# A change to a kernel

A Trainium2 kernel in raw Bass. Each change is traced through the code before it is run; then its result is given, and at the end why.

## The inputs

From the reference program:

~~~python
D_MODEL = 1024
BATCH = 1
SEQ = 256
DEPTH = 2
N_HEADS = 8
HEAD_DIM = 64
V_HEAD_DIM = 2 * HEAD_DIM
ATTN_QK_W = N_HEADS * 2 * HEAD_DIM
ATTN_V_W = N_HEADS * V_HEAD_DIM
Q_BLOCK = 128
CONV_W = 1024
CONV_K = 3
NUM_BUCKETS = 32
MAX_DISTANCE = 128
FF_DENSE = 2816
N_EXPERTS = 8
TOP_K = 2
FF_EXPERT = 3584
RMS_EPS = 1e-6
IN_W = 2 * ATTN_QK_W + ATTN_V_W + 3 * CONV_W + 2 * D_MODEL
N_DENSE_LAYERS = (DEPTH + 1) // 2
N_MOE_LAYERS = DEPTH // 2
kernel_name = "hybrid_diffattn_shortconv_moe_trunk"
_drawn_inputs = setup_inputs
def setup_inputs(seed: int = 0) -> dict:
    key = jax.random.key(seed)
    ks = jax.random.split(key, 17)
    f32 = jnp.float32
    nrm = lambda k, shape, s: (jax.random.normal(k, shape, f32) * s)
    x = jax.random.normal(ks[0], (BATCH, SEQ, D_MODEL), f32)
    rel_bias = nrm(ks[1], (NUM_BUCKETS, N_HEADS), 0.5)
    mix_norm_g = 1.0 + nrm(ks[2], (DEPTH, D_MODEL), 0.02)
    w_in = nrm(ks[3], (DEPTH, D_MODEL, IN_W), D_MODEL ** -0.5)
    lam_qk = nrm(ks[4], (DEPTH, 4, HEAD_DIM), 0.1)
    subln_g = 1.0 + nrm(ks[5], (DEPTH, V_HEAD_DIM), 0.02)
    conv_w = nrm(ks[6], (DEPTH, CONV_K, CONV_W), CONV_K ** -0.5)
    w_o_attn = nrm(ks[7], (DEPTH, ATTN_V_W, D_MODEL), ATTN_V_W ** -0.5)
    w_o_conv = nrm(ks[8], (DEPTH, CONV_W, D_MODEL), CONV_W ** -0.5)
    w_o = nrm(ks[9], (DEPTH, D_MODEL, D_MODEL), D_MODEL ** -0.5)
    ffn_norm_g = 1.0 + nrm(ks[10], (DEPTH, D_MODEL), 0.02)
    dense_w_gate_up = nrm(ks[11], (N_DENSE_LAYERS, D_MODEL, 2 * FF_DENSE), D_MODEL ** -0.5)
    dense_w_down = nrm(ks[12], (N_DENSE_LAYERS, FF_DENSE, D_MODEL), FF_DENSE ** -0.5)
    router_w = nrm(ks[13], (N_MOE_LAYERS, D_MODEL, N_EXPERTS), D_MODEL ** -0.5)
    expert_w_gate_up = nrm(ks[14], (N_MOE_LAYERS, N_EXPERTS, D_MODEL, 2 * FF_EXPERT), D_MODEL ** -0.5)
    expert_w_down = nrm(ks[15], (N_MOE_LAYERS, N_EXPERTS, FF_EXPERT, D_MODEL), FF_EXPERT ** -0.5)
    final_norm_g = 1.0 + nrm(ks[16], (D_MODEL,), 0.02)
    return {"x": x, "rel_bias": rel_bias, "mix_norm_g": mix_norm_g, "w_in": w_in,
            "lam_qk": lam_qk, "subln_g": subln_g, "conv_w": conv_w,
            "w_o_attn": w_o_attn, "w_o_conv": w_o_conv, "w_o": w_o,
            "ffn_norm_g": ffn_norm_g, "dense_w_gate_up": dense_w_gate_up,
            "dense_w_down": dense_w_down, "router_w": router_w,
            "expert_w_gate_up": expert_w_gate_up, "expert_w_down": expert_w_down,
            "final_norm_g": final_norm_g}
def setup_inputs(seed=0):
    import zlib
    import numpy as np
    out = dict(_drawn_inputs(seed))
    spreads = {}
    factors = {}
    for name, (base, spread) in spreads.items():
        noise = np.random.default_rng([zlib.crc32(name.encode()), seed]).standard_normal(out[name].shape)
        drawn = base * np.exp(spread * noise) if base else spread * noise
        out[name] = __import__('jax').numpy.asarray(drawn.astype(out[name].dtype))
    for name, factor in factors.items():
        out[name] = (out[name] * factor).astype(out[name].dtype)
    return out
~~~

## The kernel

This version passes the check below. Parts that the changes do not touch are left out, as marked.

~~~python
import math
from contextlib import ExitStack
import concourse.bass as bass
from concourse import mybir
P = 128
F32 = mybir.dt.float32
F32R = mybir.dt.float32r
I32 = mybir.dt.int32
ALU = mybir.AluOpType
ACT = mybir.ActivationFunctionType
AX = mybir.AxisListType.X
D = 1024
SEQ = 256
TT = SEQ // P
KC = D // P
HEADS = 8
# ... lines 17 to 19 left out
DEPTH = 2
FF = 2816
FE = 3584
EXPERTS = 8
# ... lines 24 to 27 left out
FFW = 256
FSTEPS = FF // FFW
MSTEPS = FE // CHUNK
SLOTS = 3
COLS = EXPERTS + SLOTS + 1
LINE = 384
BIG = 1e30
MIX_HALVES = 44
DENSE_HALVES = 3 * FSTEPS
# ... lines 37 to 40 left out
MOE0 = 2 * MIX_HALVES + DENSE_HALVES
# ... lines 42 to 82 left out
def build(nc, x, rel_bias, mix_norm_g, w_in, lam_qk, subln_g, conv_w, w_o_attn, w_o_conv, w_o,
# ... lines 84 to 86 left out
    with ExitStack() as ctx:
        def sb(name, shape, dt=F32):
            return ctx.enter_context(nc.sbuf_tensor(name, shape, dt))
        def sem(name):
            return ctx.enter_context(nc.semaphore(name))
# ... lines 92 to 94 left out
        X = sb("X", [P, TT, D])
# ... lines 96 to 102 left out
        cT_hi = sb("cT_hi", [P, KC * SEQ], F32R)
# ... lines 104 to 113 left out
        bias = sb("bias", [P, HEADS, LINE])
# ... lines 115 to 122 stand in the diff
        gsub = sb("gsub", [P, DEPTH, P])
# ... lines 124 to 127 left out
        nmax = sb("nmax", [P, 4])
# ... lines 129 to 147 stand in the diff
            return buf[:, :].rearrange("p (k t) -> p k t", t=SEQ)
# ... lines 149 to 154 left out
        hrow, merged = tok_d(q_buf), tok_d(q_buf)
        qT, kT = k_tok(q_buf), k_tok(k_buf)
        v_rows, sig_attn, sig_conv = tok_d(v_buf), tok_d(k_buf), tok_d(v_buf)
        gain = yT[:, :]
# ... lines 159 to 162 left out
        pick_r = cT_hi[:, 1536:1792].rearrange("p (t j) -> p t j", t=TT)
        spread_r = cT_hi[:, 1792:2048].rearrange("p (t j) -> p t j", t=TT)
        pick = prob[:, 0, 0:256].rearrange("p (t j) -> p t j", t=TT)
        xg_hi, xg_lo = hT_hi[:, 0:D], hT_lo[:, 0:D]
        hr_hi, hr_lo = tok_d(aT_hi), tok_d(aT_lo)
        x_in, relb_in, bucket_in, lam_in, sub_in, conv_in, rtr_in, gain_in = (
            sem(n) for n in ("x_in", "relb_in", "bucket_in", "lam_in", "sub_in", "conv_in", "rtr_in", "gain_in"))
# ... lines 170 to 173 left out
        const_ready = sem("const_ready")
# ... lines 175 to 178 left out
        pool_step = sem("pool_step")
        x_new = sem("x_new")
        ss_ready, hrow_ready, norm_ps = sem("ss_ready"), sem("hrow_ready"), sem("norm_ps")
        hT_hi_ready, hT_lo_ready = sem("hT_hi_ready"), sem("hT_lo_ready")
# ... lines 183 to 189 left out
        sig_ready, mT_hi_ready, mT_lo_ready = sem("sig_ready"), sem("mT_hi_ready"), sem("mT_lo_ready")
        d_silu, d_rows, d_turn, d_hi, d_lo = sem("d_silu"), sem("d_rows"), sem("d_turn"), sem("d_hi"), sem("d_lo")
        rtr_hi_ready, rtr_lo_ready, hr_hi_ready, hr_lo_ready = (
# ... lines 193 to 202 stand in the diff
            if n >= RAW:
# ... lines 204 to 206 left out
        def split_hi(act, n, cyc=0):
            act.wait_ge(landed[n % RAW], 16 * (n // RAW + 1) + 16 * cyc)
            if n >= SPLIT:
                act.wait_ge(half_used, n - SPLIT + 1 + RAW * cyc)
            act.activation(w_hi[:, n % SPLIT, :], w_raw[:, n % RAW, :], ACT.Copy).then_inc(hi_ready, 1)
        def split_lo(dve, n, cyc=0):
            dve.wait_ge(hi_ready, n + 1 + RAW * cyc)
            dve.tensor_tensor(w_lo[:, n % SPLIT, :], w_raw[:, n % RAW, :], w_hi[:, n % SPLIT, :],
                              ALU.subtract).then_inc(lo_ready, 1)
# ... lines 216 to 277 left out
        block = ctx.enter_context(nc.Block())
# ... lines 279 to 345 left out
        def _(pool):
            pool.memset(ident[:, :], 0.0).then_inc(pool_step, 1)
            pool.memset(ones[:, :], 1.0).then_inc(pool_step, 1)
            pool.memset(uT[:, :, :], 0.0).then_inc(pool_step, 1)
            pool.wait_ge(pool_step, 3)
            pool.affine_select(out=ident[:, :], in_=ident[:, :], compare_op=ALU.not_equal, fill=1.0, base=0,
# ... lines 352 to 361 stand in the diff
                act.wait_ge(line_ps, h + 1)
                act.activation(bias[:, h, :], bank[4 + h % 4][:, 0:LINE], ACT.Copy).then_inc(line_sb, 1)
# ... lines 364 to 381 left out
            def next_gain(q, source):
                act.wait_ge(hrow_ready, 2 * q)
                act.wait_ge(cT_lo_ready, q + 1)
                act.dma_start(gain, source.partition_broadcast(P)).then_inc(gain_in, 16)
# ... lines 386 to 393 stand in the diff
                        next_gain(3, ffn_norm_g[1])
                        act.dma_start(rtr[:, :].rearrange("p (k e) -> p k e", e=EXPERTS),
                                      router_w[0].rearrange("(k p) e -> p k e", p=P)).then_inc(rtr_in, 16)
# ... lines 397 to 469 left out
            def dense():
# ... lines 471 to 482 left out
                with act.Fori(0, (FSTEPS - 1) // 2) as it:
                    for i in range(2):
# ... lines 485 to 489 left out
                        split_hi(act, n + 4, it)
                        act.wait_ge(half_used, n + 2 + RAW * it)
                        silu(m)
# ... lines 493 to 515 stand in the diff
                def silu(b, m):
                    act.wait_ge(e_rows, MSTEPS * b + m + 1)
                    act.activation(part[:, 0:CHUNK], bank[0][:, :], ACT.Silu).then_inc(e_silu, 1)
# ... lines 519 to 532 stand in the diff
                    act.wait_ge(spread_ps, b + 1)
                    act.activation(spread_r, bank[7][:, 0:SEQ].rearrange("p (t j) -> p t j", t=TT),
                                   ACT.Copy).then_inc(spread_ready, 1)
                    act.activation(gate[:, :], bank[7][:, SEQ:SEQ + 1], ACT.Copy).then_inc(spread_ready, 1)
                    with act.Fori(1, MSTEPS) as m:
# ... lines 538 to 542 left out
                        act.wait_ge(half_used, MOE0 + 8 + RAW * cm)
                        silu(b, m)
# ... lines 545 to 551 stand in the diff
            norm_hi(0)
# ... lines 553 to 561 left out
            norm_sums(3)
# ... lines 563 to 570 stand in the diff
                act.activation(part[:, :], X[:, t, :], ACT.Square, accum_out=ssq[:, t:t + 1]).then_inc(ss_ready, 1)
                act.wait_ge(ss_ready, 8 + t + 1)
        @block.vector
        def _(dve):
            count = [0]
            def chain(ins):
                count[0] += 1
                ins.then_inc(dve_step, 1)
                dve.wait_ge(dve_step, count[0])
# ... lines 580 to 599 stand in the diff
                    for g in range(2):
# ... lines 601 to 604 left out
            def mixer(layer):
                n0 = MIX0[layer]
                for s in range(MIX_HALVES + 1):
# ... lines 608 to 610 left out
                    for kind, i in jobs:
                        if kind == "scores":
                            for m in range(2):
# ... lines 614 to 616 left out
                                chain(dve.tensor_tensor(prob[:, m, :], bank[4 + m][:, 0:LINE], bias[:, i, :],
                                                        ALU.add))
# ... lines 619 to 626 stand in the diff
                        banks = [bank[2 * (u % 2) + t] for t in range(TT)]
# ... lines 628 to 658 left out
                    for kind, i in jobs:
# ... lines 660 to 667 left out
                        if kind == "scores":
# ... lines 669 to 680 left out
                            for t, c0, c1 in ((0, 0, P), (1, P, LINE)):
                                dve.scalar_tensor_tensor(out=wgt[:, c0:c1], in0=prob[:, 1, c0:c1],
                                                         scalar=recip[:, 2 * t + 1:2 * t + 2], in1=wgt[:, c0:c1],
                                                         op0=ALU.mult, op1=ALU.add).then_inc(wgt_ready, 1)
# ... lines 685 to 697 stand in the diff
                            dve.tensor_tensor(k_tok(aT_lo)[:, i, :], bank[6][:, 0:SEQ], k_tok(aT_hi)[:, i, :],
                                              ALU.subtract).then_inc(aT_lo_ready, 1)
                        if kind == "turn_u":
                            dve.wait_ge(uT_ready, 2 * (2 * layer + i) + 2)
                            for tap in (2, 1, 0):
                                for c in range(4):
                                    w = convT[:, layer, tap, 4 * i + c:4 * i + c + 1]
                                    src = uT[:, c, tap:tap + SEQ]
                                    if tap == 2:
                                        ins = dve.tensor_scalar(yTv[:, c, :], src, w, None, ALU.mult)
                                    else:
                                        ins = dve.scalar_tensor_tensor(out=yTv[:, c, :], in0=src, scalar=w,
# ... lines 710 to 730 left out
            def dense():
# ... lines 732 to 757 left out
                for t in range(TT):
                    for hf in range(2):
# ... lines 760 to 844 stand in the diff
                        dve.tensor_copy(dst, bank[b][:, :]).then_inc(xg_dve, 1)
                def take_y(b):
                    for hf in range(2):
                        dve.wait_ge(y_hi_ready, 2 * b + hf + 1)
                        dve.scalar_tensor_tensor(out=y_lo[:, CHUNK * hf:CHUNK * (hf + 1)], in0=bank[4 + hf][:, :],
                                                 scalar=gate[:, 0:1], in1=y_hi[:, CHUNK * hf:CHUNK * (hf + 1)],
                                                 op0=ALU.mult, op1=ALU.subtract).then_inc(y_lo_ready, 1)
# ... lines 852 to 858 stand in the diff
                    dve.wait_ge(e_silu, MSTEPS * b + m + 1)
                    dve.wait_ge(e_lo, MSTEPS * b + m + 1)
                    dve.tensor_tensor(rows[:, 0:CHUNK], bank[1][:, :], part[:, 0:CHUNK], ALU.mult).then_inc(e_rows, 1)
# ... lines 862 to 885 stand in the diff
                        cm = c + m - 1
                        split_lo(dve, MOE0 + 6, cm)
                        turn_lo(b, m - 1)
                        for i in range(7, 11):
                            split_lo(dve, MOE0 + i, cm)
                        gated(b, m)
# ... lines 892 to 897 stand in the diff
            chain(dve.memset(relb[NBUCKETS:64, :], -BIG))
# ... lines 899 to 936 left out
        def _(pe):
# ... lines 938 to 1033 left out
            def dense():
# ... lines 1035 to 1069 left out
                with pe.Fori(0, (FSTEPS - 1) // 2) as it:
                    for i in range(2):
                        m = 2 * it + 1 + i
                        gate_up(n0 + 2 + 3 * i, it)
                        down(n0 + 4 + 3 * i, it, m - 1)
# ... lines 1075 to 1084 stand in the diff
                                      lo[:, k, P * t:P * t + P], rtr_hi[:, e], rtr_lo[:, e], k == 0, k == KC - 1)
# ... lines 1086 to 1101 stand in the diff
                        for c in range(4):
                            for t in range(TT):
                                k = k0 + c
                                ins = pe.matmul(bank[b][:, P * c:P * c + P], src[:, t, P * k:P * k + P], pick_r[:, t, :],
                                                start=t == 0, stop=t == TT - 1)
                        ins.then_inc(gather_ps, 1)
# ... lines 1108 to 1121 left out
                def down(n, cyc, b, m):
                    pe.wait_ge(e_lo, MSTEPS * b + m + 2)
                    for i in range(2):
                        pe.wait_ge(lo_ready, n + i + 1 + RAW * cyc)
                        for j in range(2):
                            whi, wlo = half_parts(n + i, 2, j)
                            at = slice(P * (2 * i + j), P * (2 * i + j) + P)
                            for hf in range(2):
                                cols = slice(CHUNK * hf, CHUNK * (hf + 1))
                                ins = product(pe, bank[4 + hf][:, :], ffT_hi[:, at], ffT_lo[:, at],
                                              whi[:, cols], wlo[:, cols], False, False)
                        ins.then_inc(half_used, 1)
                def scatter(b, i):
                    t, hf = i // 2, i % 2
                    bk = (6, 7, 3, 6)[i]
                    if i == 3:
                        pe.wait_ge(x_add, 4 * b + 1)
                    cols = slice(CHUNK * hf, CHUNK * (hf + 1))
# ... lines 1140 to 1182 stand in the diff
                    scatter(blocks, i)
            pe.wait_ge(const_ready, 4)
# ... lines 1185 to 1222 left out
~~~

## The check

Each version is built for the chip and then run in the instruction-level simulator with its race detector on. The run must end, and the outputs must be finite and agree with the reference within bounds. A version can fail by a data race, a semaphore race, a deadlock, NaN or inf, wrong values, a read of memory that it has not written, or a refusal by the build. The simulator fills memory that was never written with NaN and refuses most reads of bytes that still belong to an earlier tile.

## Change 1, to the kernel above

~~~diff
--- before.py
+++ after.py
@@ -115,8 +115,7 @@
         ident = sb("ident", [P, P])
         before = sb("before", [P, P])
         ones = sb("ones", [P, P])
-        iota_j = sb("iota_j", [P, P])
-        iota_e = sb("iota_e", [P, EXPERTS])
+        iota_1 = sb("iota_1", [P, P])
         zero_r = sb("zero_r", [P, CHUNK], F32R)
         relb = sb("relb", [64, HEADS])
         relb_bc = sb("relb_bc", [64, P])
@@ -129,19 +128,35 @@
         psum_row = sb("psum_row", [P, 4])
         recip = sb("recip", [P, 4])
         ssq = sb("ssq", [P, 2])
-        nw = [sb(f"nw{i}", [P, 2]) for i in range(3)]
+        nw = [sb(f"nw{i}", [P, 2]) for i in range(2)]
         nwi = sb("nwi", [P, 2], I32)
         rtr = sb("rtr", [P, KC * EXPERTS])
         rtr_hi = sb("rtr_hi", [P, KC * EXPERTS], F32R)
         rtr_lo = sb("rtr_lo", [P, KC * EXPERTS], F32R)
-        rt = sb("rt", [P, 16, TT, EXPERTS])
-        rs = sb("rs", [P, 12, TT])
-        posb = sb("posb", [P, TT, COLS])
-        cwb = sb("cwb", [P, TT, COLS])
+        beats = sb("beats", [P, TT, EXPERTS, EXPERTS])
+        ties = sb("ties", [P, TT, EXPERTS, EXPERTS])
+        earlier = sb("earlier", [P, EXPERTS, EXPERTS])
+        rank = sb("rank", [P, TT, EXPERTS])
+        chosen = sb("chosen", [P, 2, TT, EXPERTS])
+        picked = sb("picked", [P, 2, TT, EXPERTS])
+        mask = sb("mask", [P, TT, EXPERTS])
+        first = sb("first", [P, TT, EXPERTS])
+        beyond = sb("beyond", [P, TT, EXPERTS])
+        top = sb("top", [P, 2, TT])
+        gap = sb("gap", [P, TT])
+        places = sb("places", [P, 3, EXPERTS])
+        over = sb("over", [P, EXPERTS])
+        count_a = sb("count_a", [P, EXPERTS])
+        count_b = sb("count_b", [P, EXPERTS])
+        slot_no = sb("slot_no", [P, SLOTS, EXPERTS])
+        slot_of = sb("slot_of", [P, SLOTS, EXPERTS])
+        src = sb("src", [P, 5, EXPERTS])
+        terms = sb("terms", [P, 5, SLOTS, EXPERTS])
+        found = sb("found", [P, 5, SLOTS])
+        seats = sb("seats", [P, 2 * TT, COLS])
+        seat = sb("seat", [P, 2 * TT])
         ctl = sb("ctl", [P, 4])
         ctl_i = sb("ctl_i", [P, 4], I32)
-        pcol = sb("pcol", [P, TT])
-        gcol = sb("gcol", [P, TT])
         gate = sb("gate", [P, 1])
         bank = [ctx.enter_context(nc.psum_tensor(f"bank{b}", [P, CHUNK], F32)) for b in range(8)]
         def k_tok(buf):
@@ -193,10 +208,13 @@
             sem("rtr_hi_ready"), sem("rtr_lo_ready"), sem("hr_hi_ready"), sem("hr_lo_ready"))
         logits_ps, gap_ready, gap_exp, mask_ready, place_ps = (
             sem("logits_ps"), sem("gap_ready"), sem("gap_exp"), sem("mask_ready"), sem("place_ps"))
+        rank_ready, places_out, first_ready, gates_ready = (
+            sem("rank_ready"), sem("places_out"), sem("first_ready"), sem("gates_ready"))
         route_ready, moe_init = sem("route_ready"), sem("moe_init")
         e_silu, e_rows, e_turn, e_hi, e_lo = sem("e_silu"), sem("e_rows"), sem("e_turn"), sem("e_hi"), sem("e_lo")
         y_hi_ready, y_lo_ready, scatter_ps, x_add = sem("y_hi_ready"), sem("y_lo_ready"), sem("scatter_ps"), sem("x_add")
-        pick_ready, spread_ps, spread_ready = sem("pick_ready"), sem("spread_ps"), sem("spread_ready")
+        pick_r_ready, pick_ready = sem("pick_r_ready"), sem("pick_ready")
+        spread_ps, spread_ready = sem("spread_ps"), sem("spread_ready")
         gather_ps, xg_act, xg_dve = sem("gather_ps"), sem("xg_act"), sem("xg_dve")
         col_ready, moe_step = sem("col_ready"), sem("moe_step")
         def load_half(sp, n, src, cyc=0):
@@ -352,10 +370,54 @@
                                pattern=[[-1, P]], channel_multiplier=1).then_inc(const_ready, 1)
             pool.affine_select(out=before[:, :], in_=ones[:, :], compare_op=ALU.is_gt, fill=0.0, base=0,
                                pattern=[[1, P]], channel_multiplier=-1).then_inc(const_ready, 1)
-            pool.iota(iota_j[:, :], pattern=[[1, P]], base=0, channel_multiplier=0,
+            pool.iota(iota_1[:, :], pattern=[[1, P]], base=1, channel_multiplier=0,
                       allow_small_or_imprecise_dtypes=True).then_inc(const_ready, 1)
-            pool.iota(iota_e[:, :], pattern=[[1, EXPERTS]], base=0, channel_multiplier=0,
-                      allow_small_or_imprecise_dtypes=True).then_inc(const_ready, 1)
+            pool.affine_select(out=earlier[:, :, :], in_=ones[:, 0:EXPERTS * EXPERTS].rearrange("p (e j) -> p e j", e=EXPERTS),
+                               compare_op=ALU.is_gt, fill=0.0, base=0,
+                               pattern=[[1, EXPERTS], [-1, EXPERTS]], channel_multiplier=0).then_inc(const_ready, 1)
+            count = [3]
+            def chain(ins):
+                count[0] += 1
+                ins.then_inc(pool_step, 1)
+                pool.wait_ge(pool_step, count[0])
+            for i in range(SLOTS):
+                chain(pool.memset(slot_no[:, i, :], float(i)))
+            chain(pool.iota(src[:, 0, :], pattern=[[1, EXPERTS]], base=0, channel_multiplier=0,
+                            allow_small_or_imprecise_dtypes=True))
+            chain(pool.memset(seats[:, :, EXPERTS:COLS], 0.0))
+            chain(pool.memset(ctl[:, :], 0.0))
+            for t in range(TT):
+                pool.wait_ge(hr_hi_ready, t + 1)
+                pool.tensor_tensor(hr_lo[:, t, :], hrow[:, t, :], hr_hi[:, t, :], ALU.subtract).then_inc(hr_lo_ready, 1)
+            pool.wait_ge(places_out, 1)
+            chain(pool.tensor_scalar(over[:, :], places[:, 2, :], float(P), None, ALU.is_gt))
+            a, b = over, count_a
+            for step in (1, 2, 4):
+                chain(pool.tensor_copy(b[:, 0:step], a[:, 0:step]))
+                chain(pool.tensor_tensor(b[:, step:EXPERTS], a[:, step:EXPERTS], a[:, 0:EXPERTS - step], ALU.add))
+                a, b = b, (count_b if b is count_a else count_a)
+            chain(pool.tensor_scalar(ctl[:, 0:1], a[:, EXPERTS - 1:EXPERTS], float(EXPERTS), None, ALU.add))
+            chain(pool.tensor_tensor(b[:, :], a[:, :], over[:, :], ALU.subtract))
+            chain(pool.tensor_tensor(slot_of[:, :, :], slot_no[:, :, :],
+                                     b[:, :].unsqueeze(1).to_broadcast([P, SLOTS, EXPERTS]), ALU.subtract))
+            chain(pool.tensor_scalar(slot_of[:, :, :], slot_of[:, :, :], 0.0, None, ALU.is_equal))
+            chain(pool.tensor_tensor(slot_of[:, :, :], slot_of[:, :, :],
+                                     over[:, :].unsqueeze(1).to_broadcast([P, SLOTS, EXPERTS]), ALU.mult))
+            pool.wait_ge(first_ready, 1)
+            chain(pool.tensor_tensor(beyond[:, :, :], mask[:, :, :], first[:, :, :], ALU.subtract))
+            chain(pool.tensor_scalar(src[:, 1:3, :], places[:, 0:2, :], float(P - 1), None, ALU.subtract))
+            chain(pool.tensor_tensor(src[:, 1:3, :], src[:, 1:3, :], beyond[:, :, :], ALU.mult))
+            pool.wait_ge(gates_ready, 1)
+            chain(pool.tensor_copy(src[:, 3:5, :], seats[:, TT:2 * TT, 0:EXPERTS]))
+            for i in range(SLOTS):
+                chain(pool.tensor_tensor(terms[:, :, i, :], src[:, :, :],
+                                         slot_of[:, i:i + 1, :].to_broadcast([P, 5, EXPERTS]), ALU.mult))
+            for n in (4, 2):
+                chain(pool.tensor_tensor(terms[:, :, :, 0:n], terms[:, :, :, 0:n], terms[:, :, :, n:2 * n], ALU.add))
+            chain(pool.tensor_tensor(found[:, :, :], terms[:, :, :, 0], terms[:, :, :, 1], ALU.add))
+            chain(pool.tensor_copy(seats[:, :, EXPERTS:EXPERTS + SLOTS], found[:, 1:5, :]))
+            chain(pool.tensor_copy(ctl[:, 1:1 + SLOTS], found[:, 0, :]))
+            pool.tensor_copy(ctl_i[:, :], ctl[:, :]).then_inc(route_ready, 1)
         @block.scalar
         def _(act):
             for h in range(HEADS):
@@ -386,8 +448,11 @@
             def mixer(layer):
                 n0 = MIX0[layer]
                 for s in range(MIX_HALVES + 1):
-                    if s < MIX_HALVES and (layer == 0 or s + 2 < MIX_HALVES):
+                    if s < MIX_HALVES:
                         split_hi(act, n0 + s + 2)
+                    if s == 38 and layer == 1:
+                        act.wait_ge(rtr_in, 16)
+                        act.activation(rtr_hi[:, :], rtr[:, :], ACT.Copy).then_inc(rtr_hi_ready, 1)
                     if s == 30 and layer == 0:
                         next_gain(1, ffn_norm_g[0])
                     if s == 30 and layer == 1:
@@ -493,23 +558,22 @@
                 turn_hi(FSTEPS - 1)
                 split_hi(act, n0 + DENSE_HALVES + 1)
             def experts():
-                act.wait_ge(rtr_in, 16)
-                act.activation(rtr_hi[:, :], rtr[:, :], ACT.Copy).then_inc(rtr_hi_ready, 1)
                 act.wait_ge(hrow_ready, 8)
                 for t in range(TT):
                     act.activation(hr_hi[:, t, :], hrow[:, t, :], ACT.Copy).then_inc(hr_hi_ready, 1)
+                split_hi(act, MOE0 + 2)
                 act.wait_ge(gap_ready, 1)
-                act.activation(rs[:, 4, :], rs[:, 3, :], ACT.Exp).then_inc(gap_exp, 1)
-                act.wait_ge(route_ready, 1)
-                blocks = act.value_load(ctl_i[0:1, 0:1], min_val=EXPERTS, max_val=EXPERTS + SLOTS)
+                act.activation(gap[:, :], gap[:, :], ACT.Exp).then_inc(gap_exp, 1)
+                act.wait_ge(place_ps, 1)
+                act.activation(places[:, :, :].rearrange("p a e -> p (a e)"), bank[5][:, 0:3 * EXPERTS],
+                               ACT.Copy).then_inc(places_out, 1)
                 def gathered(g):
                     for i, b, dst in ((0, 6, xg_hi[:, 0:CHUNK]), (2, 3, xg_lo[:, 0:CHUNK])):
                         act.wait_ge(gather_ps, 4 * g + i + 1)
                         act.activation(dst, bank[b][:, :], ACT.Copy).then_inc(xg_act, 1)
                 def take_y(b):
                     act.wait_ge(half_used, MOE0 + BLOCK_HALVES * b)
-                    act.wait_ge(scatter_ps, 4 * b + 1)
-                    act.wait_ge(spread_ready, 2 * b + 1)
+                    act.wait_ge(spread_ready, 2 * b)
                     for hf in range(2):
                         act.activation(y_hi[:, CHUNK * hf:CHUNK * (hf + 1)], bank[4 + hf][:, :], ACT.Copy,
                                        scale=gate[:, 0:1]).then_inc(y_hi_ready, 1)
@@ -519,14 +583,14 @@
                 def turn_hi(b, m):
                     act.wait_ge(e_turn, MSTEPS * b + m + 1)
                     act.activation(ffT_hi, bank[2][:, :], ACT.Copy).then_inc(e_hi, 1)
-                act.wait_ge(moe_init, 1)
-                gathered(0)
-                with act.Fori(0, blocks) as b:
+                def block(b, opening=False):
                     c = CYCLES * b
-                    split_hi(act, MOE0, c)
-                    split_hi(act, MOE0 + 1, c)
-                    take_y(b)
-                    for i in range(2, 6):
+                    if not opening:
+                        split_hi(act, MOE0, c)
+                        split_hi(act, MOE0 + 1, c)
+                        take_y(b)
+                        split_hi(act, MOE0 + 2, c)
+                    for i in range(3, 6):
                         split_hi(act, MOE0 + i, c)
                     act.wait_ge(half_used, MOE0 + 4 + BLOCK_HALVES * b)
                     silu(b, 0)
@@ -545,7 +609,18 @@
                         split_hi(act, MOE0 + 11, cm)
                     turn_hi(b, MSTEPS - 1)
                     gathered(b + 1)
+                act.wait_ge(moe_init, 1)
+                gathered(0)
+                block(0, opening=True)
+                with act.Fori(1, EXPERTS) as b:
+                    block(b)
+                act.wait_ge(route_ready, 1)
+                blocks = act.value_load(ctl_i[0:1, 0:1], min_val=EXPERTS, max_val=EXPERTS + SLOTS)
+                with act.If(blocks > EXPERTS):
+                    with act.Fori(EXPERTS, blocks) as b:
+                        block(b)
                 take_y(blocks)
+                return blocks
             norm_sums(0)
             split_hi(act, 0)
             split_hi(act, 1)
@@ -563,8 +638,7 @@
             norm_hi(3)
             act.wait_ge(hrow_ready, 8)
             act.dma_start(gain, final_norm_g.partition_broadcast(P)).then_inc(gain_in, 16)
-            experts()
-            blocks = act.value_load(ctl_i[0:1, 0:1], min_val=EXPERTS, max_val=EXPERTS + SLOTS)
+            blocks = experts()
             act.wait_ge(x_add, 4 * blocks + 4)
             act.wait_ge(e_rows, MSTEPS * EXPERTS)
             for t in range(TT):
@@ -580,20 +654,19 @@
             def rsqrt_of(sums, scale, n):
                 v, t, y = nw[0][:, 0:n], nw[1][:, 0:n], nwi[:, 0:n].bitcast(F32)
                 chain(dve.tensor_scalar(v, sums, scale, EPS, ALU.mult, ALU.add))
-                chain(dve.tensor_scalar(nwi[:, 0:n], v.bitcast(I32), 1, None, ALU.logical_shift_right))
-                chain(dve.tensor_scalar(nwi[:, 0:n], nwi[:, 0:n], -1.0, float(0x5F3759DF), ALU.mult, ALU.add))
+                chain(dve.tensor_scalar(nwi[:, 0:n], v.bitcast(I32), -0.5, float(0x5F3759DF), ALU.mult, ALU.add))
                 chain(dve.tensor_scalar(v, v, -0.5, None, ALU.mult))
                 for _ in range(3):
                     chain(dve.tensor_tensor(t, y, y, ALU.mult))
                     chain(dve.tensor_tensor(t, t, v, ALU.mult))
                     chain(dve.scalar_tensor_tensor(out=y, in0=t, scalar=1.5, in1=y, op0=ALU.add, op1=ALU.mult))
-                chain(dve.tensor_copy(nw[2][:, 0:n], y))
+                return y
             def norm_rows(q):
                 dve.wait_ge(ss_ready, 2 * q + 2)
-                rsqrt_of(ssq[:, 0:TT], 1.0 / D, TT)
+                y = rsqrt_of(ssq[:, 0:TT], 1.0 / D, TT)
                 dve.wait_ge(gain_in, 16 * (q + 1))
                 for t in range(TT):
-                    dve.scalar_tensor_tensor(out=hrow[:, t, :], in0=X[:, t, :], scalar=nw[2][:, t:t + 1], in1=gain,
+                    dve.scalar_tensor_tensor(out=hrow[:, t, :], in0=X[:, t, :], scalar=y[:, t:t + 1], in1=gain,
                                              op0=ALU.mult, op1=ALU.mult).then_inc(hrow_ready, 1)
             def norm_lo(q):
                 for t in range(TT):
@@ -619,8 +692,12 @@
                             chain(dve.tensor_reduce(nmax[:, 0:2], prob[:, :, 0:P], AX, ALU.max, negate=True))
                             dve.tensor_reduce(nmax[:, 2:4], prob[:, :, P:LINE], AX, ALU.max,
                                               negate=True).then_inc(biased, 1)
-                    if s < MIX_HALVES and (layer == 0 or s + 2 < MIX_HALVES):
+                    if s < MIX_HALVES:
                         split_lo(dve, n0 + s + 2)
+                    if s == 38 and layer == 1:
+                        dve.wait_ge(rtr_hi_ready, 1)
+                        dve.tensor_tensor(rtr_lo[:, :], rtr[:, :], rtr_hi[:, :],
+                                          ALU.subtract).then_inc(rtr_lo_ready, 1)
                     for u in range(UNITS):
                         if last_half(u) != s - 1:
                             continue
@@ -685,13 +762,13 @@
                             dve.wait_ge(wgt_ready, 2 * head + 2)
                         if kind == "values":
                             dve.wait_ge(o_ss, 2 * head + 2)
-                            rsqrt_of(ssq[:, 0:TT], 1.0 / P, TT)
+                            y = rsqrt_of(ssq[:, 0:TT], 1.0 / P, TT)
                             if head:
                                 pl, ph = (layer, i - 1) if i else (layer - 1, HEADS - 1)
                                 job_in_bank(dve, pl, ("turn_a", ph), 6)
                             for t in range(TT):
                                 dve.scalar_tensor_tensor(out=arow[:, t, :], in0=bank[7][:, P * t:P * t + P],
-                                                         scalar=nw[2][:, t:t + 1], in1=gsub[:, layer, :],
+                                                         scalar=y[:, t:t + 1], in1=gsub[:, layer, :],
                                                          op0=ALU.mult, op1=ALU.mult).then_inc(arow_ready, 1)
                         if kind == "turn_a":
                             dve.wait_ge(aT_hi_ready, head + 1)
@@ -760,85 +837,66 @@
                         dve.tensor_tensor(X[:, t, CHUNK * hf:CHUNK * (hf + 1)], X[:, t, CHUNK * hf:CHUNK * (hf + 1)],
                                           bank[4 + 2 * t + hf][:, :], ALU.add).then_inc(x_new, 1)
             def route():
-                def col(i, t):
-                    return rs[:, i, t:t + 1]
-                def first_max(src, i_max, i_eq, i_one):
-                    chain(dve.tensor_reduce(rs[:, i_max, :], src, AX, ALU.max))
+                logits = bank[4][:, 0:TT * EXPERTS].rearrange("p (t e) -> p t e", t=TT)
+                square = [P, TT, EXPERTS, EXPERTS]
+                dve.wait_ge(const_ready, 4)
+                dve.wait_ge(logits_ps, 1)
+                chain(dve.tensor_copy(rank[:, :, :], logits))
+                row, col = rank[:, :, :].unsqueeze(2).to_broadcast(square), rank[:, :, :].unsqueeze(3).to_broadcast(square)
+                dve.tensor_tensor(beats[:, :, :, :], row, col, ALU.is_gt).then_inc(rank_ready, 1)
+                dve.tensor_tensor(ties[:, :, :, :], row, col, ALU.is_equal).then_inc(rank_ready, 1)
+                dve.wait_ge(rank_ready, 2)
+                chain(dve.tensor_tensor(ties[:, :, :, :], ties[:, :, :, :],
+                                        earlier[:, :, :].unsqueeze(1).to_broadcast(square), ALU.mult))
+                chain(dve.tensor_tensor(beats[:, :, :, :], beats[:, :, :, :], ties[:, :, :, :], ALU.add))
+                chain(dve.tensor_reduce(rank[:, :, :], beats[:, :, :, :], AX, ALU.add))
+                dve.tensor_scalar(mask[:, :, :], rank[:, :, :], 2.0, None, ALU.is_lt).then_inc(mask_ready, 1)
+                for r in range(2):
+                    ins = dve.tensor_scalar(chosen[:, r, :, :], rank[:, :, :], float(r), None, ALU.is_equal)
+                    ins.then_inc(rank_ready, 1)
+                dve.wait_ge(rank_ready, 4)
+                both = [P, 2, TT, EXPERTS]
+                for r in range(2):
+                    ins = dve.tensor_tensor(picked[:, r, :, :], chosen[:, r, :, :], logits, ALU.mult)
+                    ins.then_inc(rank_ready, 1)
+                dve.wait_ge(rank_ready, 6)
+                chain(dve.tensor_reduce(top[:, :, :], picked[:, :, :, :], AX, ALU.add))
+                dve.tensor_tensor(gap[:, :], top[:, 1, :], top[:, 0, :], ALU.subtract).then_inc(gap_ready, 1)
+                dve.wait_ge(place_ps, 1)
+                place = bank[5][:, 0:TT * EXPERTS].rearrange("p (t e) -> p t e", t=TT)
+                dve.wait_ge(mask_ready, 1)
+                dve.scalar_tensor_tensor(out=first[:, :, :], in0=place, scalar=float(P), in1=mask[:, :, :],
+                                         op0=ALU.is_lt, op1=ALU.mult).then_inc(first_ready, 1)
+                dve.wait_ge(first_ready, 1)
+                chain(dve.scalar_tensor_tensor(out=seats[:, 0:TT, 0:EXPERTS], in0=place, scalar=1.0, in1=first[:, :, :],
+                                               op0=ALU.add, op1=ALU.mult))
+                for t in range(TT):
+                    dve.tensor_scalar(pick_r[:, t, :], iota_1[:, :], seats[:, t, 0:1], None,
+                                      ALU.is_equal).then_inc(pick_r_ready, 1)
+                dve.wait_ge(gap_exp, 1)
+                chain(dve.tensor_scalar(top[:, 1, :], gap[:, :], 1.0, None, ALU.add))
+                chain(dve.reciprocal(top[:, 0, :], top[:, 1, :]))
+                chain(dve.tensor_tensor(top[:, 1, :], gap[:, :], top[:, 0, :], ALU.mult))
+                chain(dve.tensor_tensor(picked[:, :, :, :], chosen[:, :, :, :],
+                                        top[:, :, :].unsqueeze(3).to_broadcast(both), ALU.mult))
+                dve.tensor_tensor(seats[:, TT:2 * TT, 0:EXPERTS], picked[:, 0, :, :], picked[:, 1, :, :],
+                                  ALU.add).then_inc(gates_ready, 1)
+                dve.wait_ge(gates_ready, 1)
+            def experts():
+                for sm, n in ((e_rows, 1), (e_lo, 1), (y_hi_ready, 2), (scatter_ps, 4), (x_add, 4)):
+                    dve.sem_inc(sm, n)
+                dve.sem_inc(moe_init, 1)
+                split_lo(dve, MOE0 + 2)
+                route()
+                def make_pick(g, rest_only=False):
+                    dve.tensor_copy(seat[:, :], seats[:, :, bass.ds(g, 1)].rearrange("p c o -> p (c o)")).then_inc(col_ready, 1)
+                    dve.wait_ge(col_ready, g + 1)
                     for t in range(TT):
-                        chain(dve.tensor_scalar(rt[:, i_eq, t, :], src[:, t, :], col(i_max, t), None, ALU.is_equal))
-                        chain(dve.tensor_tensor(rt[:, i_eq, t, :], rt[:, i_eq, t, :], rt[:, 15, 0, :], ALU.mult))
-                    chain(dve.tensor_reduce(rs[:, 10, :], rt[:, i_eq, :, :], AX, ALU.min))
-                    for t in range(TT):
-                        chain(dve.tensor_scalar(rt[:, i_one, t, :], rt[:, 15, 0, :], col(10, t), None, ALU.is_equal))
-                dve.wait_ge(const_ready, 4)
-                chain(dve.tensor_scalar(rt[:, 15, 0, :], iota_e[:, :], 99.0, None, ALU.subtract))
-                dve.wait_ge(logits_ps, 1)
-                chain(dve.tensor_copy(rt[:, 0, :, :], bank[4][:, 0:TT * EXPERTS].rearrange("p (t e) -> p t e", t=TT)))
-                first_max(rt[:, 0, :, :], 0, 1, 2)
-                chain(dve.scalar_tensor_tensor(out=rt[:, 3, :, :], in0=rt[:, 2, :, :], scalar=-BIG, in1=rt[:, 0, :, :],
-                                               op0=ALU.mult, op1=ALU.add))
-                first_max(rt[:, 3, :, :], 1, 4, 5)
-                dve.tensor_tensor(rs[:, 3, :], rs[:, 1, :], rs[:, 0, :], ALU.subtract).then_inc(gap_ready, 1)
-                dve.tensor_tensor(rt[:, 6, :, :], rt[:, 2, :, :], rt[:, 5, :, :], ALU.add).then_inc(mask_ready, 1)
-                dve.wait_ge(gap_exp, 1)
-                chain(dve.tensor_scalar(rs[:, 5, :], rs[:, 4, :], 1.0, None, ALU.add))
-                chain(dve.reciprocal(rs[:, 6, :], rs[:, 5, :]))
-                chain(dve.tensor_tensor(rs[:, 7, :], rs[:, 4, :], rs[:, 6, :], ALU.mult))
-                for t in range(TT):
-                    chain(dve.tensor_scalar(rt[:, 7, t, :], rt[:, 2, t, :], col(6, t), None, ALU.mult))
-                    chain(dve.scalar_tensor_tensor(out=rt[:, 7, t, :], in0=rt[:, 5, t, :], scalar=col(7, t),
-                                                   in1=rt[:, 7, t, :], op0=ALU.mult, op1=ALU.add))
-                dve.wait_ge(place_ps, 1)
-                chain(dve.tensor_copy(rt[:, 8, :, :], bank[5][:, 0:16].rearrange("p (t e) -> p t e", t=TT)))
-                chain(dve.tensor_copy(rt[:, 9, 0, :], bank[5][:, 16:24]))
-                chain(dve.memset(posb[:, :, :], -1.0))
-                chain(dve.memset(cwb[:, :, :], 0.0))
-                chain(dve.scalar_tensor_tensor(out=rt[:, 10, :, :], in0=rt[:, 8, :, :], scalar=float(P), in1=rt[:, 6, :, :],
-                                               op0=ALU.is_lt, op1=ALU.mult))
-                chain(dve.scalar_tensor_tensor(out=rt[:, 11, :, :], in0=rt[:, 8, :, :], scalar=1.0, in1=rt[:, 10, :, :],
-                                               op0=ALU.add, op1=ALU.mult))
-                chain(dve.tensor_scalar(posb[:, :, 0:EXPERTS], rt[:, 11, :, :], 1.0, None, ALU.subtract))
-                chain(dve.tensor_copy(cwb[:, :, 0:EXPERTS], rt[:, 7, :, :]))
-                chain(dve.tensor_tensor(rt[:, 12, :, :], rt[:, 6, :, :], rt[:, 10, :, :], ALU.subtract))
-                chain(dve.scalar_tensor_tensor(out=rt[:, 12, :, :], in0=rt[:, 8, :, :], scalar=float(P - 1),
-                                               in1=rt[:, 12, :, :], op0=ALU.subtract, op1=ALU.mult))
-                chain(dve.tensor_scalar(rt[:, 9, 1, :], rt[:, 9, 0, :], float(P), None, ALU.is_gt))
-                chain(dve.memset(rt[:, 13, 0, :], 0.0))
-                for e in range(1, EXPERTS):
-                    chain(dve.tensor_tensor(rt[:, 13, 0, e:e + 1], rt[:, 13, 0, e - 1:e], rt[:, 9, 1, e - 1:e], ALU.add))
-                chain(dve.tensor_reduce(ctl[:, 0:1], rt[:, 9, 1, :], AX, ALU.add))
-                chain(dve.tensor_scalar(ctl[:, 0:1], ctl[:, 0:1], float(EXPERTS), None, ALU.add))
-                for s in range(SLOTS):
-                    chain(dve.scalar_tensor_tensor(out=rt[:, 13, 1, :], in0=rt[:, 13, 0, :], scalar=float(s),
-                                                   in1=rt[:, 9, 1, :], op0=ALU.is_equal, op1=ALU.mult))
-                    chain(dve.tensor_tensor(rt[:, 14, 0, :], rt[:, 13, 1, :], iota_e[:, :], ALU.mult))
-                    chain(dve.tensor_reduce(ctl[:, 1 + s:2 + s], rt[:, 14, 0, :], AX, ALU.add))
-                    for t in range(TT):
-                        chain(dve.tensor_tensor(rt[:, 14, 0, :], rt[:, 13, 1, :], rt[:, 12, t, :], ALU.mult))
-                        chain(dve.tensor_tensor(rt[:, 14, 1, :], rt[:, 13, 1, :], rt[:, 7, t, :], ALU.mult))
-                        c = EXPERTS + s
-                        chain(dve.tensor_reduce(posb[:, t, c:c + 1], rt[:, 14, 0, :], AX, ALU.add))
-                        chain(dve.tensor_reduce(cwb[:, t, c:c + 1], rt[:, 14, 1, :], AX, ALU.add))
-                        chain(dve.tensor_scalar(posb[:, t, c:c + 1], posb[:, t, c:c + 1], 1.0, None, ALU.subtract))
-                dve.tensor_copy(ctl_i[:, :], ctl[:, :]).then_inc(route_ready, 1)
-            def experts():
-                dve.wait_ge(rtr_hi_ready, 1)
-                dve.tensor_tensor(rtr_lo[:, :], rtr[:, :], rtr_hi[:, :], ALU.subtract).then_inc(rtr_lo_ready, 1)
-                for t in range(TT):
-                    dve.wait_ge(hr_hi_ready, t + 1)
-                    dve.tensor_tensor(hr_lo[:, t, :], hrow[:, t, :], hr_hi[:, t, :], ALU.subtract).then_inc(hr_lo_ready, 1)
-                route()
-                dve.wait_ge(route_ready, 1)
-                blocks = dve.value_load(ctl_i[0:1, 0:1], min_val=EXPERTS, max_val=EXPERTS + SLOTS)
-                def make_pick(g):
-                    dve.tensor_copy(pcol[:, :], posb[:, :, bass.ds(g, 1)].rearrange("p t o -> p (t o)")).then_inc(col_ready, 1)
-                    dve.tensor_copy(gcol[:, :], cwb[:, :, bass.ds(g, 1)].rearrange("p t o -> p (t o)")).then_inc(col_ready, 1)
-                    dve.wait_ge(col_ready, 2 * g + 2)
-                    for t in range(TT):
-                        dve.tensor_scalar(pick[:, t, :], iota_j[:, :], pcol[:, t:t + 1], None,
+                        dve.tensor_scalar(pick[:, t, :], iota_1[:, :], seat[:, t:t + 1], None,
                                           ALU.is_equal).then_inc(pick_ready, 1)
-                        dve.tensor_scalar(pick_r[:, t, :], iota_j[:, :], pcol[:, t:t + 1], None,
-                                          ALU.is_equal).then_inc(pick_ready, 1)
+                        if not rest_only:
+                            dve.tensor_scalar(pick_r[:, t, :], iota_1[:, :], seat[:, t:t + 1], None,
+                                              ALU.is_equal).then_inc(pick_r_ready, 1)
                 def gathered(g):
                     for i, b, dst in ((1, 7, xg_hi[:, CHUNK:D]), (3, 6, xg_lo[:, CHUNK:D])):
                         dve.wait_ge(gather_ps, 4 * g + i + 1)
@@ -852,7 +910,7 @@
                 def add_scattered(b):
                     for i, bk in enumerate((6, 7, 3, 6)):
                         t, hf = i // 2, i % 2
-                        dve.wait_ge(scatter_ps, 4 * b + i + 2)
+                        dve.wait_ge(scatter_ps, 4 * b + i + 1)
                         dve.tensor_tensor(X[:, t, CHUNK * hf:CHUNK * (hf + 1)], X[:, t, CHUNK * hf:CHUNK * (hf + 1)],
                                           bank[bk][:, :], ALU.add).then_inc(x_add, 1)
                 def gated(b, m):
@@ -862,24 +920,19 @@
                 def turn_lo(b, m):
                     dve.wait_ge(e_hi, MSTEPS * b + m + 1)
                     dve.tensor_tensor(ffT_lo, bank[2][:, :], ffT_hi, ALU.subtract).then_inc(e_lo, 1)
-                chain(dve.memset(gate[:, :], 0.0))
-                chain(dve.memset(cT_hi[:, 1792:2048].bitcast(F32), 0.0))
-                for hf in range(2):
-                    chain(dve.memset(bank[4 + hf][:, :], 0.0))
-                for s in (scatter_ps, spread_ready, e_rows, e_lo):
-                    dve.sem_inc(s, 1)
-                dve.sem_inc(moe_init, 1)
-                make_pick(0)
-                gathered(0)
-                with dve.Fori(0, blocks) as b:
+                def block(b, opening=False):
                     c = CYCLES * b
-                    split_lo(dve, MOE0, c)
-                    split_lo(dve, MOE0 + 1, c)
-                    take_y(b)
-                    for i in range(2, 6):
+                    if not opening:
+                        split_lo(dve, MOE0, c)
+                        split_lo(dve, MOE0 + 1, c)
+                        take_y(b)
+                        split_lo(dve, MOE0 + 2, c)
+                    for i in range(3, 6):
                         split_lo(dve, MOE0 + i, c)
                     gated(b, 0)
-                    add_scattered(b)
+                    if not opening:
+                        add_scattered(b)
+                    dve.wait_ge(route_ready, 1)
                     dve.wait_ge(spread_ps, b + 1)
                     make_pick(b + 1)
                     with dve.Fori(1, MSTEPS) as m:
@@ -892,6 +945,15 @@
                         split_lo(dve, MOE0 + 11, cm)
                     turn_lo(b, MSTEPS - 1)
                     gathered(b + 1)
+                make_pick(0, rest_only=True)
+                gathered(0)
+                block(0, opening=True)
+                with dve.Fori(1, EXPERTS) as b:
+                    block(b)
+                blocks = dve.value_load(ctl_i[0:1, 0:1], min_val=EXPERTS, max_val=EXPERTS + SLOTS)
+                with dve.If(blocks > EXPERTS):
+                    with dve.Fori(EXPERTS, blocks) as b:
+                        block(b)
                 take_y(blocks)
                 add_scattered(blocks)
             chain(dve.memset(zero_r[:, :].bitcast(F32), 0.0))
@@ -1075,10 +1137,10 @@
                         turn(m)
                 down(n0 + DENSE_HALVES - 1, 0, FSTEPS - 1)
             def experts():
-                pe.wait_ge(hT_lo_ready, 16)
                 pe.wait_ge(rtr_lo_ready, 1)
                 hi, lo = k_tok(hT_hi), k_tok(hT_lo)
                 for t in range(TT):
+                    pe.wait_ge(hT_lo_ready, 12 + 2 * (t + 1))
                     for k in range(KC):
                         e = slice(EXPERTS * k, EXPERTS * (k + 1))
                         ins = product(pe, bank[4][:, EXPERTS * t:EXPERTS * (t + 1)], hi[:, k, P * t:P * t + P],
@@ -1086,16 +1148,13 @@
                 ins.then_inc(logits_ps, 1)
                 pe.wait_ge(mask_ready, 1)
                 pe.wait_ge(const_ready, 4)
-                mask = rt[:, 6, :, :]
                 for dst, terms in ((slice(0, 8), ((before, 0),)), (slice(8, 16), ((ones, 0), (before, 1))),
                                    (slice(16, 24), ((ones, 0), (ones, 1)))):
                     for i, (left, t) in enumerate(terms):
                         ins = pe.matmul(bank[5][:, dst], left[:, :], mask[:, t, :], start=i == 0, stop=i == len(terms) - 1)
                 ins.then_inc(place_ps, 1)
-                pe.wait_ge(route_ready, 1)
-                blocks = pe.value_load(ctl_i[0:1, 0:1], min_val=EXPERTS, max_val=EXPERTS + SLOTS)
                 def gather(g):
-                    pe.wait_ge(pick_ready, 4 * g + 4)
+                    pe.wait_ge(pick_r_ready, 2 * g + 2)
                     for i, (src, k0, b) in enumerate(((hr_hi, 0, 6), (hr_hi, 4, 7), (hr_lo, 0, 3), (hr_lo, 4, 6))):
                         if i == 3:
                             pe.wait_ge(xg_act, 2 * g + 1)
@@ -1140,43 +1199,60 @@
                     pe.matmul(bank[bk][:, :], spread_r[:, t, :], y_hi[:, cols], start=True, stop=False)
                     pe.matmul(bank[bk][:, :], spread_r[:, t, :], y_lo[:, cols], start=False,
                               stop=True).then_inc(scatter_ps, 1)
-                def spread(b):
-                    pe.wait_ge(x_add, 4 * b + 2)
+                def spread(b, opening):
+                    if not opening:
+                        pe.wait_ge(x_add, 4 * b + 2)
+                    pe.wait_ge(pick_ready, 2 * b + 2)
                     for t in range(TT):
                         pe.transpose(bank[7][:, P * t:P * t + P], pick[:, t, :], ident[:, :])
                     for t in range(TT):
-                        ins = pe.matmul(bank[7][:, SEQ:SEQ + 1], pick[:, t, :], gcol[:, t:t + 1],
+                        ins = pe.matmul(bank[7][:, SEQ:SEQ + 1], pick[:, t, :], seat[:, TT + t:TT + t + 1],
                                         start=t == 0, stop=t == TT - 1)
                     ins.then_inc(spread_ps, 1)
                 pe.wait_ge(hr_lo_ready, 2)
                 pe.wait_ge(moe_init, 1)
-                gather(0)
-                with pe.Fori(0, blocks) as b:
+                def block(b, opening=False):
                     c = CYCLES * b
                     pe.wait_ge(xg_act, 2 * b + 2)
                     pe.wait_ge(xg_dve, 2 * b + 2)
                     up(MOE0, c, 0)
                     up(MOE0 + 2, c, 1)
-                    pe.wait_ge(y_lo_ready, 2 * b + 2)
+                    if opening:
+                        pe.wait_ge(first_ready, 1)
+                        pe.wait_ge(places_out, 1)
+                    else:
+                        pe.wait_ge(y_lo_ready, 2 * b)
                     for hf in range(2):
                         pe.matmul(bank[4 + hf][:, :], zero_r[:, 0:P], zero_r[:, :], start=True, stop=False,
                                   skip_group_check=True)
-                    for i in range(3):
-                        scatter(b, i)
+                    if not opening:
+                        for i in range(3):
+                            scatter(b, i)
                     turn(b, 0)
-                    scatter(b, 3)
-                    spread(b)
+                    if not opening:
+                        scatter(b, 3)
+                    spread(b, opening)
                     with pe.Fori(1, MSTEPS) as m:
                         cm = c + m - 1
                         up(MOE0 + 4, cm, 0)
                         up(MOE0 + 6, cm, 1)
                         down(MOE0 + 8, cm, b, m - 1)
                         turn(b, m)
-                    pe.wait_ge(spread_ready, 2 * b + 3)
-                    pe.wait_ge(x_add, 4 * b + 4)
+                    pe.wait_ge(spread_ready, 2 * b + 2)
+                    if not opening:
+                        pe.wait_ge(x_add, 4 * b + 4)
                     gather(b + 1)
                     down(MOE0 + BLOCK_HALVES - 2, c, b, MSTEPS - 1)
-                pe.wait_ge(y_lo_ready, 2 * blocks + 2)
+                gather(0)
+                block(0, opening=True)
+                with pe.Fori(1, EXPERTS) as b:
+                    block(b)
+                pe.wait_ge(route_ready, 1)
+                blocks = pe.value_load(ctl_i[0:1, 0:1], min_val=EXPERTS, max_val=EXPERTS + SLOTS)
+                with pe.If(blocks > EXPERTS):
+                    with pe.Fori(EXPERTS, blocks) as b:
+                        block(b)
+                pe.wait_ge(y_lo_ready, 2 * blocks)
                 pe.wait_ge(xg_act, 2 * blocks + 2)
                 pe.wait_ge(xg_dve, 2 * blocks + 2)
                 for i in range(4):
~~~

### Trace

1. Hunks in order.
- Buffers: `iota_1` replaces `iota_j`/`iota_e`; `nw` shrinks to 2; new routing buffers `beats`…`seat`.
- New semaphores `rank_ready`, `places_out`, `first_ready`, `gates_ready`, `pick_r_ready`.
- Pool: `earlier`, `slot_no`, `seats`, `ctl`, `hr_lo`, slot search, `route_ready`.
- Act mixer: `split_hi` to `n0+45` in layer 1; `rtr_hi` at s == 38.
- Act experts: `split_hi(MOE0+2)`, `gap` Exp, `places` from bank 5, `take_y` waits, peeled block 0, `If`.
- DVE `rsqrt_of`: shift fused into a multiply; returns `y`.
- DVE mixer: `split_lo`, `rtr_lo`.
- DVE `route`, seeds, `make_pick`, `add_scattered`, peeled block.
- PE: `hT_lo_ready` per tile, `gather` on `pick_r_ready`, `spread`, peeled block.

2. `rsqrt_of`. The seed is −0.5·bits + 0x5F3759DF in fp32, written as I32; it differs from the shift form only by rounding, and three Newton steps follow. Every step is in `chain`, so `y` is complete on return. The next write of `nwi` follows a chained write to `nw[0]` and, in `norm_rows`, `ss_ready`; the readers are earlier instructions on DVE's in-order queue.

3. Halves. MIX0[1] = 44+33 = 77, MOE0 = 121. At s = 42, 43 layer 1 now splits halves 121, 122; both `experts()` split 123; the opening block starts at i = 3, half 124. Blocks b ≥ 1 split 0, 1, 2, then 3–5. Each half is split once, so `hi_ready` and `lo_ready` keep their counts. The sync engine's loading of expert halves before `route_ready` is in lines left out.

4. Router weights. The DMA is at s == 30, Act waits `rtr_in` 16 at s == 38, DVE waits `rtr_hi_ready` 1, PE waits `rtr_lo_ready` 1. PE's logits waits are 14 and 16; `norm_lo` loops t outer, g inner, two per tile, after 12 from q = 0..2. Tile 0 is complete at 14.

5. Bank 4 and bank 5 readers. PE writes bank 4 until `logits_ps`; DVE alone reads it, last in `picked`, waited by `rank_ready` 6 before `first_ready`. Bank 5 is written by PE, which increments `place_ps` to 1. Two readers are then released by the same value:
- Act: `act.wait_ge(place_ps, 1)`, then `act.activation(places..., bank[5][:, 0:3 * EXPERTS], ACT.Copy)`.
- DVE: `dve.wait_ge(place_ps, 1)`, then `scalar_tensor_tensor(out=first, in0=place, ...)` with `place = bank[5][:, 0:16]`, and again `out=seats[:, 0:TT, 0:EXPERTS], in0=place`.
Does anything order them? DVE's waits here are `place_ps`, `mask_ready`, `first_ready`; `places_out` is waited only by Pool and PE. DVE's `gap_exp` wait comes after both reads, and the Exp precedes Act's bank 5 read anyway. Act does not wait on `first_ready`. Both read all 128 partitions, so all quadrants. The Trainium skill, page "PSUM — Partial Sum Buffer", states that two engines on one bank and quadrant at once collide, a ScalarE read against a VectorE read included, and that colliding readers get wrong data. In the old code only DVE read bank 5. This is an unordered bank conflict, new with the change.

6. PE's zeroing of banks 4 and 5 in the opening block waits `first_ready` 1 and `places_out` 1. The `seats` read of bank 5 comes after `first_ready`. Is it covered? It is chained before the `pick_r` writes; `gather(0)` waits `pick_r_ready` 2 and precedes `block(0)` on PE. That wait closes it.

7. Pool. `earlier[e, j]` keeps 1 where e − j > 0; `rank` counts strictly greater logits plus earlier ties, so ranks 0 and 1 are the top two. `const_ready` still reaches 4. Prefix sum: step 1 writes `count_a` from `over`, step 2 `count_b`, step 4 `count_a`; afterwards a = `count_a`, b = `count_b`, which gets the exclusive sum. `mask` is read after `first_ready`, which DVE raises after its `mask_ready` wait. `src[1:3]` = (place − 127)·beyond gives seat 1 for place 128, matching `iota_1`. Column 11 of `seats` is zeroed by the memset. All Pool operands are SBUF. `beyond`, `found`, `terms` are written before their reads, each in `chain`. `hr_lo` (in `aT_lo`) is written after `hr_hi_ready`, and PE waits `hr_lo_ready` 2.

8. `make_pick`. `make_pick(0)` copies column 0 of `seats` after `gates_ready` 1, and Pool writes only columns 8–10 later. `col_ready` waits g+1: 1, then 2 in block 0. `pick_r_ready`: route gives 2, each later pick 2, so `gather(g)` at 2g+2 fits; `pick_ready` is 2 after `make_pick(0)`, so `spread(0)` at 2 fits, `spread(7)` at 16. `make_pick(b+1)` overwrites `seat`, `pick` after `spread_ps` b+1, and `pick_r` after `gathered(b)` waited `gather_ps` 4b+4. `route_ready` is waited in every block before column 8 can be read, and before DVE's `value_load`.

9. Seeded counts. Seeds: `e_rows` 1, `e_lo` 1, `y_hi_ready` 2, `scatter_ps` 4, `x_add` 4.
- `take_y(1)` on DVE waits `y_hi_ready` 3, 4: seed plus Act's first two. PE waits `y_lo_ready` 2b = 2.
- `add_scattered(1)` waits 5..8: seed plus four scatters of block 1.
- `scatter(1, 3)` waits `x_add` 5, `spread(1)` 6, the block end 8. The last wait 4·blocks+4 = 36 for 8 blocks: 4 + 8·4.
- `spread_ready` has no seed: block 0 gives 2; PE waits 2b+2 = 2, Act's `take_y(1)` waits 2.
- Bank 7 in `spread(0)`: the earlier DVE read in `gathered(0)` is covered by `xg_dve` 2.

10. Removed wait `scatter_ps` 4b+1 in Act's `take_y`. It guarded `y_hi` against the previous scatters. `take_y(2)` waits `half_used` MOE0 + 2·BLOCK_HALVES, raised by the last `down` of block 1, which PE issues after the scatters of block 1. The Trainium skill, page "TensorE: Matmul & The Clock Gate", states matmuls complete in program order, so the reads are finished. The removed memsets of `gate`, `spread_r` and banks 4–5 served only `take_y(0)` and `scatter(0)`, which no longer run.

11. Seeding time. The `sem_inc` calls now precede `route()`. Act and PE wait `moe_init` 1 before any wait on seeded semaphores. `gap` is written by DVE, overwritten by Act after `gap_ready`, read after `gap_exp`. Act's `hr_hi` precedes its `gap_ready` wait, so Pool's `hr_lo` and `gather(0)` form no cycle. `If` around `Fori` is new on Act, DVE and PE; how the builder treats it is not visible in the printed lines. Space growth is about 2 KiB per partition.

12. Weighing. Counts, first writes and the removed waits close. The one open place is step 5: Act's copy into `places` and DVE's two reads of `place` touch bank 5 with no order on any schedule, both released by `place_ps` 1. The doubt is whether the detector reports a read against a read; if not, the version would probably pass, with the fused seed and the `If` as lesser risks. The forecast is a bank conflict on bank 5, met at routing in layer 1.

Verdict before the run: it fails with a data race (chance of passing: 38 in 100).

### Result

The version failed with a data race.

~~~text
PsumBankConflict: PSUM bank conflict (core 0): DVE READ(bank5) and the earlier Activation READ(bank5) both use PSUM bank 5, partitions 0-31, and nothing orders them: the earlier instruction is Activation instruction #404 and engine DVE is only synchronized with Activation instructions through #402.
Prior Instruction I-1530 : ACT Activation wait:S[place_ps]>=1 out=[dt.float32@places_set:[[24, 128], [1, 24]]] in=[dt.float32@bank5_set:[[512, 128], [1, 24]], 0, 1, 0] func=ActivationFunctionType.Copy  update:S[places_out]++1
Current Instruction I-3472 : DVE TensorScalarPtr wait:S[mask_ready]>=1 out=[dt.float32@first_set:[[16, 128], [1, 16]]] in=[dt.float32@bank5_set:[[512, 128], [1, 16]], 128, dt.float32@mask_set:[[16, 128], [1, 16]]] op0=AluOpType.is_lt reverse0=False op1=AluOpType.mult reverse1=False apply_transpose=False is_tensor_scalar_addr=False is_scalar_tensor_tensor=True is_tensor_tensor_scan=False negate_second_output=False  update:S[first_ready]++1
~~~

## Trying a fix

Step 5 found this: the message's Activation #404, I-1530, writes `places` from bank 5 and DVE's I-3472 writes `first`; both follow `place_ps` 1. DVE, synchronized only through #402, must wait for `places_out` before its first bank 5 read; that also covers the `seats` read.

~~~diff
--- before.py
+++ after.py
@@ -864,4 +864,5 @@
                 dve.tensor_tensor(gap[:, :], top[:, 1, :], top[:, 0, :], ALU.subtract).then_inc(gap_ready, 1)
                 dve.wait_ge(place_ps, 1)
+                dve.wait_ge(places_out, 1)
                 place = bank[5][:, 0:TT * EXPERTS].rearrange("p (t e) -> p t e", t=TT)
                 dve.wait_ge(mask_ready, 1)
~~~

Act's copy itself raises `places_out`, so both DVE reads follow it. No cycle forms: Act needs `gap_ready`, which DVE raised earlier, and `place_ps`, which PE raises after `mask_ready`. PE's zeroing already waits for both readers. No count or space changes. The remaining risk is a later fault in the peeled block, the `If` or the left-out sync code that the early stop hid; the printed counts close, so passing is likelier than not. Chance of passing: 77 in 100.

The patched version passed the check.

The run confirms that ordering DVE's reads behind `places_out` clears the conflict and that no second fault stops the simulator; the patched version was not run on a chip. It is a cure: Act's copy must finish before DVE reads bank 5. It gives up letting DVE form `first` before or during Act's Exp and copy. The `place_ps` wait that stays above the new line is now implied. No other printed place needs the same mend.

## Why change 1 failed

The rule comes from the Trainium skill, page "PSUM — Partial Sum Buffer": two engines on one bank and quadrant at once collide, reads against reads included. Before the change DVE alone took these counts out of bank 5, so a wait for PE's write was enough. By that page a chip would be harmed whenever the reads overlap: a collision error and wrong read data (not run).

The trace in hindsight. Step 5 decided it, and its finding holds. Its sentence that in the old code only DVE read bank 5 is true of the routing counts alone: Act's `take_y` read `bank[4 + hf]` in the old code too. The result settles step 12's doubt: the detector reports a read against a read. The patched version keeps the fused seed and the `If` around `Fori`, which settles those doubts for the simulator only; whether that run entered the body of the `If` is not shown.

Step 3 rested on left-out lines for the loading of halves and for `MIX0`; step 4 took two `hT_lo_ready` increments per tile from a partly printed `norm_lo`; step 9 did not see the left-out bodies of PE's `up` and `turn`.

To carry over. When a change moves a PSUM read to a second engine, list every engine that touches that bank after the producer's semaphore; two engines on one bank and quadrant, readers included, need an order between themselves, and a shared wait for the producer does not give one.
